# A change to a kernel

A Trainium2 kernel in raw Bass. Each change is traced through the code before it is run; then its result is given, and at the end why.

## The inputs

From the reference program:

~~~python
D_MODEL = 1024
BATCH = 1
SEQ = 256
DEPTH = 1
DEC_BATCH = 1
DEC_SEQ = 1024
PAST_LEN = 128
D_MIX = D_MODEL
CONV_W = D_MIX // 2
CONV_K = 3
N_HEADS = 4
V_DIM = (D_MIX // 2) // N_HEADS
QK_DIM = V_DIM // 2
QK_W = N_HEADS * QK_DIM
V_W = N_HEADS * V_DIM
N_GATES = 4
CHUNK = 128
N_EXPERTS = 16
EXPERT_FF = 1024
CAPACITY_FACTOR = 2
EPS = 1e-6
SPLITS = (CONV_W, 2 * CONV_W, 3 * CONV_W,
          3 * CONV_W + QK_W, 3 * CONV_W + 2 * QK_W,
          3 * CONV_W + 2 * QK_W + V_W, 3 * CONV_W + 2 * QK_W + 2 * V_W)
D_IN = 3 * CONV_W + 2 * QK_W + 2 * V_W + N_GATES * N_HEADS
kernel_name = "hybrid_conv_mlstm_ec_moe_encoder"
_drawn_inputs = setup_inputs
def setup_inputs(seed: int = 0) -> dict:
    key = jax.random.key(seed)
    ks = jax.random.split(key, 16)
    f32 = jnp.float32
    x_prompt = jax.random.normal(ks[0], (BATCH, SEQ, D_MODEL), f32)
    x_sample = jax.random.normal(ks[1], (DEC_BATCH, DEC_SEQ, D_MODEL), f32)
    norm1_g = 1.0 + 0.05 * jax.random.normal(ks[2], (DEPTH, D_MODEL), f32)
    w_in = jax.random.normal(ks[3], (DEPTH, D_MODEL, D_IN), f32) * D_MODEL ** -0.5
    conv_w = jax.random.normal(ks[4], (DEPTH, CONV_K, CONV_W), f32) * CONV_K ** -0.5
    i_bias = 0.1 * jax.random.normal(ks[5], (DEPTH, 2, N_HEADS), f32)
    f_bias = jnp.linspace(3.0, 6.0, N_HEADS, dtype=f32)[None, None, :] + \
        0.1 * jax.random.normal(ks[6], (DEPTH, 2, N_HEADS), f32)
    gate_bias = jnp.stack([i_bias[:, 0], f_bias[:, 0], i_bias[:, 1], f_bias[:, 1]], axis=1)
    head_norm_g = 1.0 + 0.05 * jax.random.normal(ks[7], (DEPTH, V_W), f32)
    w_out = jax.random.normal(ks[8], (DEPTH, D_MIX, D_MODEL), f32) * D_MIX ** -0.5
    norm2_g = 1.0 + 0.05 * jax.random.normal(ks[9], (DEPTH, D_MODEL), f32)
    w_router = jax.random.normal(ks[10], (DEPTH, D_MODEL, N_EXPERTS), f32) * D_MODEL ** -0.5
    w_gate = jax.random.normal(ks[11], (DEPTH, N_EXPERTS, D_MODEL, EXPERT_FF), f32) * D_MODEL ** -0.5
    w_up = jax.random.normal(ks[12], (DEPTH, N_EXPERTS, D_MODEL, EXPERT_FF), f32) * D_MODEL ** -0.5
    w_down = jax.random.normal(ks[13], (DEPTH, N_EXPERTS, EXPERT_FF, D_MODEL), f32) * EXPERT_FF ** -0.5
    final_g = 1.0 + 0.05 * jax.random.normal(ks[14], (D_MODEL,), f32)
    return {"x_prompt": x_prompt, "x_sample": x_sample, "norm1_g": norm1_g, "w_in": w_in,
            "conv_w": conv_w, "gate_bias": gate_bias, "head_norm_g": head_norm_g, "w_out": w_out,
            "norm2_g": norm2_g, "w_router": w_router, "w_gate": w_gate, "w_up": w_up,
            "w_down": w_down, "final_g": final_g}
def setup_inputs(seed=0):
    import zlib
    import numpy as np
    out = dict(_drawn_inputs(seed))
    spreads = {}
    factors = {'head_norm_g': 2.889, 'norm2_g': 3.206}
    for name, (base, spread) in spreads.items():
        noise = np.random.default_rng([zlib.crc32(name.encode()), seed]).standard_normal(out[name].shape)
        drawn = base * np.exp(spread * noise) if base else spread * noise
        out[name] = __import__('jax').numpy.asarray(drawn.astype(out[name].dtype))
    for name, factor in factors.items():
        out[name] = (out[name] * factor).astype(out[name].dtype)
    return out
~~~

## The kernel

This version passes the check below. Parts that the changes do not touch are left out, as marked.

~~~python
from contextlib import ExitStack
import concourse.bass as bass
from concourse import mybir
ALU = mybir.AluOpType
ACT = mybir.ActivationFunctionType
AX_X = mybir.AxisListType.X
F32 = mybir.dt.float32
F32R = mybir.dt.float32r
BF16 = mybir.dt.bfloat16
U32 = mybir.dt.uint32
P = 128
NEG = -1.0e30
# ... lines 13 to 19 left out
def hybrid_conv_mlstm_moe(nc, x_prompt, x_sample, norm1_g, w_in, conv_w, gate_bias, head_norm_g, w_out,
                          norm2_g, w_router, w_gate, w_up, w_down, final_g, y_prompt, y_sample):
    D = x_prompt.shape[2]
    SP_, SS_ = x_prompt.shape[1], x_sample.shape[1]
    T = SP_ + SS_
    KD = D // P
    NT = T // P
    NTP = SP_ // P
# ... lines 28 to 33 left out
    NE = w_gate.shape[1]
    FF = w_gate.shape[3]
    KF = FF // P
    CAPP, CAPS = 2 * SP_ // NE, 2 * SS_ // NE
    NC = CAPP + CAPS
# ... lines 39 to 46 left out
    y_chunk = [y_prompt[0, t * P:(t + 1) * P, :] for t in range(NTP)] + \
# ... lines 48 to 56 left out
    acc_d = nc.dram_tensor("acc_d", (T, D), F32).ap()
    tok_d = nc.dram_tensor("tok_d", (T, D), F32).ap()
    groups = [(0, SP_)] + [(SP_ + i * 512, 512) for i in range(SS_ // 512)]
    BATCHES = [(0, 2), (2, 6), (6, NT)]
# ... lines 61 to 64 left out
    CH = 256
# ... lines 66 to 71 left out
    for j, (kind, _, part) in enumerate(chunks):
# ... lines 73 to 86 left out
    staged = [i for i, g in enumerate(pgroups) if g[1] in ("k", "q", "v", "o", "gb")]
    stage_no = {i: s for s, i in enumerate(staged)}
    of_chunk = {j: [i for i, g in enumerate(pgroups) if g[0] == j] for j in range(-1, NCH)}
# ... lines 90 to 93 left out
    with out:
        def sem(name):
            return out.enter_context(nc.semaphore(name))
        def keep(name, shape, dt=F32):
            return out.enter_context(nc.sbuf_tensor(name, shape, dt))
        psum = out.enter_context(nc.psum_tensor("psum", [P, 8, 512], F32))
        ident = keep("ident", [P, P])
        colS = keep("colS", [P, 36, 40])
        zrow = keep("zrow", [ROWS, 1])
        aff = keep("aff", [P, NT, NE])
        logit_max = keep("logit_max", [P, NT, 4])
        HALF2, PROMPT = 32, 64
        SEL = PROMPT + NE
        AFF = keep("AFF", [SEL, SS_ // 2])
        GV = keep("GV", [SEL, P])
        GI = keep("GI", [SEL, P], U32)
        GIF = keep("GIF", [SEL, P])
        GV2 = keep("GV2", [NE, P])
        GI2 = keep("GI2", [NE, P])
# ... lines 113 to 118 stand in the diff
                for n, shape, dt in specs:
                    got[n] = s.enter_context(nc.sbuf_tensor(n, shape, dt))
                for part in inner:
                    with ExitStack() as t:
                        for n, shape, dt in part:
                            got[n] = t.enter_context(nc.sbuf_tensor(n, shape, dt))
            return got
        b = stage_buffers([
            ("hn_hi", [P, KD, T], F32R), ("hn_lo", [P, KD, T], F32R),
            ("wraw", [P, 2, KD, CH], F32), ("whi", [P, 2, KD, CH], F32R), ("wlo", [P, 2, KD, CH], F32R),
            ("stage", [P, NST, 512], F32),
            ("graw", [P, KD, 4 * H], F32), ("gbias", [P, 1], F32), ("cw", [P, 3, CW // P], F32),
            ("wg_hi", [P, KD, P], F32R), ("wg_lo", [P, KD, P], F32R), ("mst", [ROWS, NT], F32),
            ("st1", [P, 3, NT], F32)],
            [("xa", [P, NT, D], F32), ("g1", [P, D], F32), ("sq1", [P, D], F32)],
# ... lines 134 to 138 left out
        d = stage_buffers([
            ("woh", [P, KD, D], F32R), ("wol", [P, KD, D], F32R),
            ("masks", [P, 2, P], F32), ("hgb", [P, VW], F32), ("g2b", [P, D], F32), ("wr", [P, KD, NE], F32),
# ... lines 142 to 146 left out
            ("mix", [P, H, DV], F32), ("mxh", [P, 2, KD, P], F32R), ("mxl", [P, 2, KD, P], F32R),
            ("sm", [P, 2, 16], F32), ("ms", [P, 2, 3, H], F32), ("mt", [P, 2, 3, 1], F32)],
            [("woraw", [P, KD, D], F32)],
            [("xs", [P, 2, D], F32), ("x1", [P, 2, D], F32), ("tk", [P, 2, D], F32), ("tkT", [P, KD, P], F32),
             ("junk", [P, D], F32)])
        RAW, RING = 8, 6
        PIECE = KD * CH
# ... lines 154 to 166 stand in the diff
            "w_in0 w_in1 wg_hi wg_lo w_hi w_lo proj ev_act ev_dve st0 st1 st2 st3 "
            "soft rows_t rows_exp rows_nat rows_out colT_ps "
            "cst_in dcb_in col_done wo_in0 wo_in1 wo_hi wo_lo l1_0 l1_1 kT_ps wk_done u_ps st_upd st_out0 st_out1 "
            "ld0 ld1 ld_mix0 ld_mix1 ld_x0 ld_x1 padded masked qs_done s_ps x_done e_done sd_done num_ps "
            "den_done hb_done ht_done hsum og_done mix_done mixT_ps mxh_done mxl_done o_ps x1_done "
            "x1_out0 x1_out1 sum2 tk_done tk_out0 tk_out1 tkT_ps tkT_done "
# ... lines 173 to 179 stand in the diff
        ld_mix, ld_x = (S["ld_mix0"], S["ld_mix1"]), (S["ld_x0"], S["ld_x1"])
        wo_in, st_out = (S["wo_in0"], S["wo_in1"]), (S["st_out0"], S["st_out1"])
        x1_out, tk_out = (S["x1_out0"], S["x1_out1"]), (S["tk_out0"], S["tk_out1"])
        er = (S["er0"], S["er1"], S["er2"], S["er3"], S["er4"], S["er5"], S["er6"], S["er7"])
        f_in = (S["f_in0"], S["f_in1"], S["f_in2"], S["f_in3"], S["f_in4"])
        def barrier(eng, k):
            eng.drain().then_inc(S["bar"], 1)
            eng.wait_ge(S["bar"], 5 * k)
        def rows_of(row):
            return row.partition_broadcast(P).rearrange("p a n -> p (a n)")
        seqs = [(0, NTP), (NTP, NT)]
        fwd = list(range(NT))
        bwd = [c for lo, hi in seqs for c in range(hi - 1, lo - 1, -1)]
        starts = [lo for lo, _ in seqs]
        def natural(ap2, lo, hi):
            return ap2[:, lo * P:hi * P]
        def reverse(ap2, lo, hi):
            return ap2[:, hi * P - 1:lo * P - 1:-1] if lo else ap2[:, hi * P - 1::-1]
        ORDER = list(range(NTP, NT)) + list(range(NTP))
        NS = NT - NTP
        def tokens_of(n):
            return slice(ORDER[n] * P, (ORDER[n] + 1) * P)
# ... lines 202 to 204 left out
        NB = 12
        TOKEN_BANK, FIRST_BANKS = 7, (7, 6, 5)
        def raw_slot(s, j):
            return (4 * s + j) % RAW
        def raw_loads(s, j):
# ... lines 210 to 219 stand in the diff
            return psum[:, bank, 0:CH].rearrange("p (c j t) -> p c j t", c=2, j=4)
        block = out.enter_context(nc.Block())
        @block.sync
        def _(sp):
            for i, (lo, hi) in enumerate(BATCHES):
                for n in range(lo, hi):
                    sp.dma_start(b["xa"][:, n, :], x_chunk[n]).then_inc(x_in[i], 16)
                if i == 0:
                    sp.dma_start(b["g1"][:, :], rows_of(norm1_g)).then_inc(S["g1_in"], 16)
# ... lines 229 to 239 left out
            def load_state_step(i):
                if i == 0:
# ... lines 242 to 245 left out
                    with nc.allow_non_contiguous_dma(reason="decays by head"):
                        for half in range(2):
                            for dr in range(2):
                                for pr in range(2):
                                    r = 4 * dr + 2 * pr + half
                                    sp.dma_start(b["dcb"][64 * half:64 * half + 64, dr, pr, :],
                                                 decay_d[r:r + 1, :].partition_broadcast(64)
# ... lines 253 to 255 left out
                for dr, c in ((0, fwd[i]), (1, bwd[i])):
                    t = slice(c * P, (c + 1) * P)
# ... lines 258 to 272 left out
            barrier(sp, 1)
            def load_scan(n):
# ... lines 275 to 277 left out
                sp.dma_start(d["negm"][:, s, :, :], negm_d[:, t].partition_broadcast(P)).then_inc(ld[s], 16)
# ... lines 279 to 281 left out
                for half in range(2):
# ... lines 283 to 285 left out
                    sp.dma_start(d["inter"][rows, s, :, :], inter_d.rearrange("(r a) t -> a r t", a=2)[half, :, t]
                                 .partition_broadcast(64)).then_inc(ld[s], 16)
# ... lines 288 to 303 left out
            sp.dma_start(d["hgb"][:, :], rows_of(head_norm_g)).then_inc(S["cst_in"], 16)
            sp.dma_start(d["g2b"][:, :], rows_of(norm2_g)).then_inc(S["cst_in"], 16)
# ... lines 306 to 312 left out
            sp.wait_ge(S["wo_lo"], KD)
# ... lines 314 to 320 left out
            barrier(sp, 2)
            def load_weights(e, s, first=False):
                for j in range(NB):
                    if j >= RAW:
                        sp.wait_ge(S["elo"], NB * e + j - RAW + 1)
                    elif not first and j < 4:
                        sp.wait_ge(S["elo"], NB * e + j - 7)
                    elif not first:
                        sp.wait_ge(S["dn_ps"], 4 * e + j - 7)
                    raw = f["eraw"][:, raw_slot(s, j), :]
                    if j < 8:
                        w, i = (w_gate, w_up)[j % 2], j // 2
                        sp.dma_start(gate_up_tiles(raw), w[0, bass.ds(e, 1), :, i * CH:(i + 1) * CH]
                                     .rearrange("a (k p) n -> p (a k) n", p=P)).then_inc(er[raw_slot(s, j)], 16)
                    else:
                        q = j - 8
                        sp.dma_start(raw.rearrange("p (k n) -> p k n", k=2),
                                     w_down[0, bass.ds(e, 1), 2 * P * q:2 * P * (q + 1), :]
                                     .rearrange("a (k p) n -> p (a k) n", p=P)).then_inc(er[raw_slot(s, j)], 16)
            load_weights(0, 0, first=True)
            with sp.Fori(0, NE // 2 - 1) as g:
# ... lines 342 to 354 stand in the diff
            ch = Chain(pool, S["pool_ch"])
            ch(pool.memset(ident[:, :], 0.0))
            pool.affine_select(out=ident[:, :], in_=ident[:, :], compare_op=ALU.not_equal, fill=1.0, base=0,
                               pattern=[[-1, P]], channel_multiplier=1).then_inc(S["const"], 1)
            pool.memset(b["gbias"][:, :], 0.0).then_inc(S["zeroed"], 1)
            ch(pool.memset(zrow[:, :], 0.0))
# ... lines 361 to 363 left out
            for n in range(NT):
                pool.wait_ge(S["sumsq"], n + 1)
                pool.tensor_tensor(b["xa"][:, n, :], b["xa"][:, n, :], b["g1"][:, :], ALU.mult
# ... lines 367 to 371 left out
            def store_group(i):
                _, kind, part, m, t0, w = pgroups[i]
# ... lines 374 to 378 left out
                elif kind in ("v", "o"):
                    dst = (v_d if kind == "v" else o_d)[m * P:(m + 1) * P, part * CH:(part + 1) * CH]
# ... lines 381 to 383 left out
                if i == of_chunk[1][-1]:
                    pool.wait_ge(S["rows_nat"], 1)
                    pool.wait_ge(S["rows_exp"], 9)
                    with nc.allow_non_contiguous_dma(reason="one decay a chunk"):
                        for dr in range(2):
                            rows, dst = slice(32 * dr, 32 * dr + H), slice(4 * dr, 4 * dr + 4)
                            pool.dma_start(negm_d[dst, :], b["R"][rows, 4, :]).then_inc(S["rows_out"], 16)
                            pool.dma_start(inter_d[dst, :], b["R"][rows, 3, :]).then_inc(S["rows_out"], 16)
                            last = (P - 1, 0)[dr]
# ... lines 393 to 407 left out
            barrier(pool, 1)
            pool.memset(d["qz"][:, :, :, :], 0.0).then_inc(S["padded"], 1)
            ch(pool.memset(d["masks"][:, :, :], 0.0))
            ch(pool.affine_select(out=d["masks"][:, 0, :], in_=d["masks"][:, 0, :], compare_op=ALU.is_ge, fill=NEG,
                                  base=0, pattern=[[1, P]], channel_multiplier=-1))
            pool.affine_select(out=d["masks"][:, 1, :], in_=d["masks"][:, 1, :], compare_op=ALU.is_ge, fill=NEG,
                               base=0, pattern=[[-1, P]], channel_multiplier=1).then_inc(S["masked"], 1)
# ... lines 415 to 430 left out
            for n in range(NT + 1):
                if n + 1 < NT:
                    scale_queries(n + 1)
                if n >= 1:
# ... lines 435 to 437 left out
                    pool.dma_start(acc_d[t, :], d["x1"][:, m % 2, :]).then_inc(x1_out[m % 2], 16)
# ... lines 439 to 443 left out
            barrier(pool, 2)
# ... lines 445 to 447 left out
            acc_quarters = acc_d.rearrange("t (j n) -> (t j) n", j=4)
            def settle():
                pool.sem_inc(S["settled"], 1)
            def gather(e, copied):
                pool.tensor_copy(f["idx"][:, 0, :], IDX[:, bass.ds(e, 1), :].rearrange("p a n -> p (a n)")
                                 ).then_inc(S["idx_cp"], 1)
                pool.wait_ge(S["idx_cp"], copied + 1)
                settle()
                pool.indirect_dma_start(f["xg"][:, :], None, tok_d,
                                        bass.IndirectOffsetOnAxis(ap=f["idx"][:, 0, 0:1], axis=0)
                                        ).then_inc(S["gath"], 16)
                pool.indirect_dma_start(f["xgp"][:, :], None, tok_quarters,
                                        bass.IndirectOffsetOnAxis(ap=f["idx"][:, 0, 1:2], axis=0)
                                        ).then_inc(S["gath"], 16)
            def scatter(e):
                pool.wait_ge(S["y_done"], e + 1)
                settle()
                pool.indirect_dma_start(acc_d, bass.IndirectOffsetOnAxis(ap=f["idx"][:, 1, 0:1], axis=0),
                                        f["yt"][:, :], None, compute_op=ALU.add).then_inc(S["scat"], 16)
                pool.indirect_dma_start(acc_quarters, bass.IndirectOffsetOnAxis(ap=f["idx"][:, 1, 1:2], axis=0),
                                        f["yp"][:, :], None, compute_op=ALU.add).then_inc(S["scat"], 16)
            pool.wait_ge(S["sel_done"], 1)
            settle()
            gather(0, 0)
            def expert(e, first=False, last=False):
                if not last:
                    pool.wait_ge(S["exT_ps"], 3 * e + 3)
                    settle()
                    gather(e + 1, 1 + 3 * e)
                if first:
                    pool.wait_ge(S["sel_done"], 2)
                else:
                    scatter(e - 1)
                    pool.wait_ge(S["scat"], 32 * e)
                settle()
                pool.tensor_copy(f["idx"][:, 1, :], IDX[:, bass.ds(e, 1), :].rearrange("p a n -> p (a n)")
                                 ).then_inc(S["idx_cp"], 1)
                pool.tensor_copy(f["gcol"][:, :], GC[:, bass.ds(e, 1), :].rearrange("p a n -> p (a n)")
                                 ).then_inc(S["idx_cp"], 1)
                pool.wait_ge(S["idx_cp"], 1 + 3 * e + (2 if last else 3))
            expert(0, first=True)
            with pool.Fori(0, NE // 2 - 1) as g:
# ... lines 490 to 498 stand in the diff
            def tokens_high(n):
                act.wait_ge(S["xT_ps"], n + 1)
                act.activation(b["hn_hi"][:, :, n * P:(n + 1) * P], psum[:, 2 * (n % 3):2 * (n % 3) + 2, :]
                               .rearrange("p a (k t) -> p (a k) t", k=4), ACT.Copy).then_inc(S["hn_hi"], 1)
            for lo, hi in BATCHES:
                act.wait_ge(x_in[BATCHES.index((lo, hi))], 16 * (hi - lo))
                for n in range(lo, hi):
                    if n >= 1:
                        act.wait_ge(S["sumsq"], n)
                    act.activation(b["sq1"][:, :], b["xa"][:, n, :], ACT.Square, scale=D ** -0.5,
                                   accum_out=b["st1"][:, 0, n:n + 1]).then_inc(S["sumsq"], 1)
                if lo == 0:
                    for n in range(lo, hi):
                        tokens_high(n)
                elif hi < NT:
                    act.wait_ge(S["small_in"], 16 * 8)
                    act.wait_ge(S["zeroed"], 3)
                    for row, g in ((0, 0), (32, 2), (64, 1), (96, 3)):
                        w = act.activation(b["wg_hi"][:, :, row:row + H], b["graw"][:, :, g * H:(g + 1) * H], ACT.Copy)
                    w.then_inc(S["wg_hi"], 1)
            for n in range(BATCHES[0][1], NT):
                tokens_high(n)
            def split_high(j):
# ... lines 522 to 524 left out
                act.activation(b["whi"][:, j % 2, :, :], b["wraw"][:, j % 2, :, :], ACT.Copy).then_inc(S["w_hi"], 1)
            split_high(0)
            for j in range(-1, NCH):
                if 0 <= j < NCH - 1:
                    split_high(j + 1)
                for i in of_chunk[j]:
                    _, kind, part, m, t0, w = pgroups[i]
# ... lines 532 to 565 left out
                if j == 0:
                    act.wait_ge(S["zeroed"], 4)
                    for k, (q, src, scale) in enumerate(((1, b["GA"], 1.0), (3, b["LI"], 1.0), (2, b["LF"], -1.0))):
                        act.wait_ge(S["rows_t"], k + 1)
                        act.activation(b["R"][0:H, q, :], src[0:H, :], ACT.Exp, scale=scale).then_inc(S["rows_exp"], 1)
                        for lo, hi in seqs:
                            act.activation(reverse(b["R"][32:32 + H, q, :], lo, hi), natural(src[32:32 + H, :], lo, hi),
                                           ACT.Exp, scale=scale).then_inc(S["rows_exp"], 1)
# ... lines 574 to 580 left out
            barrier(act, 1)
# ... lines 582 to 586 left out
            def out_high(h):
                act.wait_ge(wo_in[h], 16)
                for k in range(4 * h, 4 * h + 4):
                    act.activation(d["woh"][:, k, :], d["woraw"][:, k, :], ACT.Copy).then_inc(S["wo_hi"], 1)
            exponentials(0)
            out_high(0)
            for n in range(NT + 2):
                if n < NT:
# ... lines 595 to 606 left out
                    for h in range(H):
                        i = act.activation(d["junkh"][:, h, :], d["ht"][:, h, :], ACT.Square, scale=DV ** -0.5,
                                           accum_out=d["ms"][:, n % 2, 0, h:h + 1])
# ... lines 610 to 615 left out
                    act.activation(d["mxh"][:, n % 2, 0:4, :], d["cvs"][:, n % 2, :, :], ACT.Copy
                                   ).then_inc(S["mxh_done"], 1)
                if n >= 2:
# ... lines 619 to 621 left out
                    act.activation(d["tkT"][:, :, :], psum[:, 1:3, :].rearrange("p a (k t) -> p (a k) t", k=4),
                                   ACT.Copy).then_inc(S["tkT_done"], 1)
                if n >= 2:
                    m = n - 2
                    act.wait_ge(S["lgmax"], m + 1)
                    act.activation(aff[:, m, :], psum[:, 3, 0:NE], ACT.Exp, bias=logit_max[:, m, 0:1],
                                   accum_out=logit_max[:, m, 1:2]).then_inc(S["exps"], 1)
                if 1 <= n <= NT:
# ... lines 630 to 633 left out
                    act.activation(d["junk"][:, :], d["x1"][:, m % 2, :], ACT.Square, scale=D ** -0.5,
                                   accum_out=d["mt"][:, m % 2, 0, :]).then_inc(S["sum2"], 1)
                if n < NT:
                    act.wait_ge(S["mixT_ps"], n + 1)
                    act.activation(d["mxh"][:, n % 2, 4:8, :], psum[:, 5, :].rearrange("p (k t) -> p k t", k=4),
                                   ACT.Copy).then_inc(S["mxh_done"], 1)
            barrier(act, 2)
            def high(e, s, h3, j, first=False):
# ... lines 642 to 644 left out
                elif not first and j < 2:
                    act.wait_ge(S["gu_ps"], 8 * e)
                elif not first:
                    act.wait_ge(S["dn_ps"], 4 * e + j - 5)
                act.activation(f["ehi"][:, j % RING, :], f["eraw"][:, raw_slot(s, j), :], ACT.Copy
# ... lines 650 to 669 stand in the diff
                tokens_high(0, 0, g, FIRST_BANKS[g])
            narrow_tokens(0, 0)
            def expert(e, s, h3, first=False, last=False):
                def ahead(j):
                    if not last:
                        high(e + 1, 1 - s, h3 + 3 * s, j)
                if not first:
                    y_out(e - 1)
                high(e, s, h3, 5, first)
                for p in range(4):
# ... lines 680 to 687 left out
                    act.activation(f["hc"][:, 2 * p:2 * p + 2, 0, :], f["hid"][:, 2 * p:2 * p + 2, 0:CAPS], ACT.Copy
                                   ).then_inc(S["hc_hi"], 1)
                    act.activation(f["hbf"][:, 2 * p:2 * p + 2, :], f["hid"][:, 2 * p:2 * p + 2, 0:CAPS], ACT.Copy
                                   ).then_inc(S["hb_bf"], 1)
                    if p < 3:
                        high(e, s, h3, 2 * p + 7)
                        if not last:
# ... lines 695 to 700 stand in the diff
                    ahead(j)
            expert(0, 0, 0, first=True)
            with act.Fori(0, NE // 2 - 1) as g:
# ... lines 704 to 717 stand in the diff
            def inverse_root(r, v, t):
                ch(dve.tensor_scalar(v, v, EPS, None, ALU.add))
                ch(dve.tensor_scalar(r.bitcast(U32), v.bitcast(U32), -0.5, float(0x5f3759df), ALU.mult, ALU.add))
                c = 1.0
                for _ in range(3):
                    ch(dve.tensor_tensor(t, r, r, ALU.mult))
                    ch(dve.tensor_tensor(t, t, v, ALU.mult))
                    ch(dve.scalar_tensor_tensor(r, t, -3.0 * c * c, r, ALU.add, ALU.mult))
                    c = -2.0 * c ** 3
                ch(dve.tensor_scalar(r, r, 1.0 / c, None, ALU.mult))
            def tokens_low(n):
                dve.wait_ge(S["hn_hi"], n + 1)
                dve.tensor_tensor(b["hn_lo"][:, :, n * P:(n + 1) * P], psum[:, 2 * (n % 3):2 * (n % 3) + 2, :]
                                  .rearrange("p a (k t) -> p (a k) t", k=4),
                                  b["hn_hi"][:, :, n * P:(n + 1) * P].bitcast(F32), ALU.subtract
                                  ).then_inc(S["hn_lo"], 1)
            for lo, hi in BATCHES:
                dve.wait_ge(S["sumsq"], hi)
                inverse_root(b["st1"][:, 1, lo:hi], b["st1"][:, 0, lo:hi], b["st1"][:, 2, lo:hi])
                for n in range(lo, hi):
                    dve.wait_ge(S["xg_done"], n + 1)
                    dve.tensor_scalar(b["xa"][:, n, :], b["xa"][:, n, :], b["st1"][:, 1, n:n + 1], None, ALU.mult
                                      ).then_inc(S["xn_done"], 1)
                if 0 < lo and hi < NT:
                    dve.wait_ge(S["wg_hi"], 1)
                    for row, g in ((0, 0), (32, 2), (64, 1), (96, 3)):
                        w = dve.tensor_tensor(b["wg_lo"][:, :, row:row + H], b["graw"][:, :, g * H:(g + 1) * H],
                                              b["wg_hi"][:, :, row:row + H].bitcast(F32), ALU.subtract)
                    w.then_inc(S["wg_lo"], 1)
                if hi < NT:
                    for n in range(lo, hi):
                        tokens_low(n)
            for n in range(*BATCHES[-1]):
                tokens_low(n)
            def split_low(j):
                dve.wait_ge(S["w_hi"], j + 1)
                dve.tensor_tensor(b["wlo"][:, j % 2, :, :], b["wraw"][:, j % 2, :, :],
                                  b["whi"][:, j % 2, :, :].bitcast(F32), ALU.subtract).then_inc(S["w_lo"], 1)
# ... lines 756 to 759 left out
            def gate_rows():
# ... lines 761 to 787 left out
                dve.tensor_tensor(by_chunk(b["GA"]), by_chunk(b["LI"]), ends, ALU.subtract).then_inc(S["rows_t"], 1)
# ... lines 789 to 799 left out
                dve.tensor_tensor(b["LF"][:, :], b["LF"][:, :], b["MM"][:, :], ALU.add).then_inc(S["rows_t"], 1)
# ... lines 801 to 832 left out
            for j in range(-1, NCH):
# ... lines 834 to 847 left out
                for i in of_chunk[j]:
# ... lines 849 to 852 left out
                    _, kind, part, m, t0, w = pgroups[i]
# ... lines 854 to 878 left out
            barrier(dve, 1)
# ... lines 880 to 891 left out
            def residual(n, h):
# ... lines 893 to 898 left out
                dve.tensor_tensor(d["x1"][:, n % 2, 512 * h:512 * h + 512], psum[:, 6 + h, :],
                                  d["xs"][:, n % 2, 512 * h:512 * h + 512], ALU.add).then_inc(S["x1_done"], 1)
# ... lines 901 to 920 left out
            def out_low(h):
                for k in range(4 * h, 4 * h + 4):
                    dve.wait_ge(S["wo_hi"], k + 1)
                    dve.tensor_tensor(d["wol"][:, k, :], d["woraw"][:, k, :], d["woh"][:, k, :].bitcast(F32),
                                      ALU.subtract).then_inc(S["wo_lo"], 1)
# ... lines 926 to 929 left out
            for n in range(NT + 2):
# ... lines 931 to 988 left out
                if n < NT:
                    dve.wait_ge(S["mxh_done"], 2 * n + 2)
                    dve.tensor_tensor(d["mxl"][:, s, 4:8, :], psum[:, 5, :].rearrange("p (k t) -> p k t", k=4),
                                      d["mxh"][:, s, 4:8, :].bitcast(F32), ALU.subtract).then_inc(S["mxl_done"], 1)
                if 1 <= n <= NT:
# ... lines 994 to 998 left out
                    inverse_root(d["mt"][:, q, 1, :], d["mt"][:, q, 0, :], d["mt"][:, q, 2, :])
# ... lines 1000 to 1002 left out
                    dve.scalar_tensor_tensor(d["tk"][:, q, :], d["x1"][:, q, :], d["mt"][:, q, 1, :], d["g2b"][:, :],
                                             ALU.mult, ALU.mult).then_inc(S["tk_done"], 1)
                if n == NT:
                    choose(both_halves, half, CAPS, 4, 8)
                if n >= 2:
                    m = n - 2
                    dve.wait_ge(S["exps"], m + 1)
                    ch(dve.reciprocal(logit_max[:, m, 2:3], logit_max[:, m, 1:2]))
                    dve.tensor_scalar(aff[:, m, :], aff[:, m, :], logit_max[:, m, 2:3], None, ALU.mult
                                      ).then_inc(S["aff_done"], 1)
            barrier(dve, 2)
            choose(both_halves, half, CAPS, 8, CAPS // 8)
            dve.tensor_copy(GIF[0:NE, :], GI[0:NE, :])
            dve.tensor_copy(GV2[:, :], GV[HALF2:HALF2 + NE, ::-1])
            ch(dve.tensor_scalar(GI2[:, :], GI[HALF2:HALF2 + NE, ::-1], float(half), None, ALU.add))
            dve.tensor_tensor(from_first[:, :], GV[0:NE, :], GV2[:, :], ALU.is_ge)
            ch(dve.tensor_tensor(GIF[0:NE, :], GIF[0:NE, :], GI2[:, :], ALU.subtract))
            ch(dve.tensor_tensor(GV[0:NE, :], GV[0:NE, :], GV2[:, :], ALU.max))
            ch(dve.tensor_tensor(GIF[0:NE, :], GIF[0:NE, :], from_first[:, :], ALU.mult))
            dve.scalar_tensor_tensor(GIF[0:NE, :], GIF[0:NE, :], float(SP_), GI2[:, :], ALU.add, ALU.add
                                     ).then_inc(S["topk"], 1)
            dve.wait_ge(S["affT_ps"], 2)
            ch(dve.tensor_copy(AFF[PROMPT:SEL, 0:SP_], psum[0:NE, 1, 0:SP_]))
            choose(slice(PROMPT, SEL), SP_, CAPP, 0, CAPP // 8)
            dve.tensor_copy(GV[PROMPT:SEL, CAPP:P].rearrange("p (a n) -> p a n", n=CAPP),
                            GV[PROMPT:SEL, 0:CAPP].rearrange("p (a n) -> p a n", a=1).to_broadcast([NE, 3, CAPP]))
            for j in range(4):
                i = dve.tensor_scalar(GIF[PROMPT:SEL, CAPP * j:CAPP * (j + 1)], GI[PROMPT:SEL, 0:CAPP], 4.0, float(j),
                                      ALU.mult, ALU.add)
            i.then_inc(S["topk"], 1)
            def by_expert(t2):
                return t2.rearrange("p (a n) -> p n a", n=PROMPT)[:, 0:NE, :]
            dve.wait_ge(S["selT_ps"], 1)
# ... lines 1036 to 1049 stand in the diff
                base = 2 * (i % 2)
                both = psum[:, base:base + 2, 0:2 * NC].rearrange("p a (t n) -> p a n t", t=2)
                dve.tensor_reduce(f["gu"][:, (i // 2) % 2, i % 2, :, :], both, AX_X, ALU.add).then_inc(S["gu_add"], 1)
            def hidden(e, p, first):
                dve.wait_ge(S["sg_done"], 4 * e + p + 1)
                if not first:
                    dve.wait_ge(S["dn_ps"], 4 * e + p - 3)
                dve.tensor_tensor(f["hid"][:, 2 * p:2 * p + 2, :], f["sg"][:, :, :], f["gu"][:, p % 2, :, 1, :], ALU.mult
                                  ).then_inc(S["hid_done"], 1)
            def hidden_low(e, p):
                dve.wait_ge(S["hc_hi"], 4 * e + p + 1)
                dve.tensor_tensor(f["hc"][:, 2 * p:2 * p + 2, 1, :], f["hid"][:, 2 * p:2 * p + 2, 0:CAPS],
                                  f["hc"][:, 2 * p:2 * p + 2, 0, :].bitcast(F32), ALU.subtract
# ... lines 1063 to 1069 left out
            def expert(e, s, first=False, last=False):
                for p in range(4):
# ... lines 1072 to 1074 left out
                    else:
                        hidden_low(e, p - 1)
                        low(e, s, 2 * p + 4)
                        if p < 3 and not last:
# ... lines 1079 to 1082 left out
                    if p == 3 and not last:
# ... lines 1084 to 1086 left out
                if not last:
                    for j in range(5):
                        low(e + 1, 1 - s, j)
            expert(0, 0, first=True)
            with dve.Fori(0, NE // 2 - 1) as g:
# ... lines 1092 to 1106 stand in the diff
            def transpose_tokens(n):
                pe.wait_ge(S["xn_done"], n + 1)
                if n >= 3:
                    pe.wait_ge(S["hn_lo"], n - 2)
                for k in range(KD):
# ... lines 1112 to 1136 left out
            for n in range(BATCHES[1][1]):
                transpose_tokens(n)
            for i, (j, kind, part, m, t0, w) in enumerate(pgroups):
# ... lines 1140 to 1186 left out
            barrier(pe, 1)
# ... lines 1188 to 1270 left out
            barrier(pe, 2)
# ... lines 1272 to 1274 left out
            def token_columns(e, g, bank):
# ... lines 1276 to 1282 left out
                tr.then_inc(S["exT_ps"], 1)
            def products(o, j, c, x, xb):
                hi = gate_up_tiles(f["ehi"][:, j % RING, :])
                lo = gate_up_tiles(f["elo"][:, j % RING, :])
                for k in range(KD):
                    pe.matmul(o[:, 0:2 * NC], hi[:, k, c], x[:, k, :, :].rearrange("p a t -> p (a t)"),
                              start=(k == 0), stop=False, skip_group_check=True)
                for k in range(KD):
                    mm = pe.matmul(o[:, NC:2 * NC], lo[:, k, c], xb[:, k, :], start=False, stop=(k == KD - 1),
                                   skip_group_check=True)
                return mm
            def down(e, s, q):
                j = 8 + q
                pe.wait_ge(S["elo"], NB * e + j + 1)
                pe.wait_ge(S["hc_lo"], 4 * e + q + 1)
                pe.wait_ge(S["hb_bf"], 4 * e + q + 1)
                for kk in range(2):
                    k = 2 * q + kk
                    for h in range(2):
                        c = slice(kk * D + 512 * h, kk * D + 512 * h + 512)
# ... lines 1303 to 1305 left out
                        pe.matmul(o, f["hbf"][:, k, :], f["elo"][:, j % RING, c], start=False, stop=(k == KF - 1))
                for kk in range(2):
                    k = 2 * q + kk
                    for i in range(4):
                        c = slice(kk * D + CH * i, kk * D + CH * (i + 1))
                        mm = pe.matmul(psum[CAPP * i:CAPP * (i + 1), 6, 0:CH], f["hid"][:, k, CAPS:NC],
                                       f["eraw"][:, raw_slot(s, j), c], start=(k == 0), stop=(k == KF - 1))
                mm.then_inc(S["dn_ps"], 1)
            for g in range(3):
                token_columns(0, g, FIRST_BANKS[g])
            def expert(e, s, first=False, last=False):
                pe.wait_ge(S["xc_lo"], 3 * e + 3)
                pe.wait_ge(S["xb_done"], e + 1)
                for p in range(4):
                    pe.wait_ge(S["elo"], NB * e + 2 * p + 2)
                    for m in range(2):
                        i = 2 * p + m
# ... lines 1323 to 1329 stand in the diff
                if not first:
                    pe.wait_ge(S["y_done"], e)
                for q in range(4):
                    down(e, s, q)
            expert(0, 0, first=True)
            with pe.Fori(0, NE // 2 - 1) as g:
# ... lines 1336 to 1342 stand in the diff
    import numpy as _np
    import concourse.bacc as _bacc
    from concourse import mybir as _mybir
    from concourse.bass_utils import run_bass_kernel_spmd as _run
    nc = _bacc.Bacc("TRN2", target_bir_lowering=False, num_devices=1)
# ... lines 1348 to 1352 left out
    outs = [("y_prompt", inputs["x_prompt"].shape), ("y_sample", inputs["x_sample"].shape)]
# ... lines 1354 to 1357 left out
    return tuple(r.results[0][f"out_{name}_dram"] for name, _ in outs)
~~~

## The check

Each version is built for the chip and then run in the instruction-level simulator with its race detector on. The run must end, and the outputs must be finite and agree with the reference within bounds. A version can fail by a data race, a semaphore race, a deadlock, NaN or inf, wrong values, a read of memory that it has not written, or a refusal by the build. The simulator fills memory that was never written with NaN and refuses most reads of bytes that still belong to an earlier tile.

## Change 1, to the kernel above

~~~diff
--- before.py
+++ after.py
@@ -113,6 +113,7 @@
         from_first = keep("from_first", [NE, P])
         GC = keep("GC", [P, NE, 2])
         IDX = keep("IDX", [P, NE, 2], U32)
+        last_idx = keep("last_idx", [P, 1], U32)
         def stage_buffers(specs, *inner):
             got = {}
             with ExitStack() as s:
@@ -154,13 +155,26 @@
         f = stage_buffers([
             ("eraw", [P, RAW, PIECE], F32), ("ehi", [P, RING, PIECE], F32R), ("elo", [P, RING, PIECE], BF16),
             ("xg", [P, D], F32), ("xgp", [P, CH], F32),
-            ("xc", [P, 2, KD, 2, NC], F32R), ("xb", [P, 2, KD, NC], BF16),
+            ("xc1", [P, KD, 2, NC], F32R), ("xb", [P, 2, KD, NC], BF16),
             ("gu", [P, 2, 2, 2, NC], F32), ("sg", [P, 2, NC], F32), ("hid", [P, KF, NC], F32),
             ("hc", [P, KF, 2, CAPS], F32R), ("hbf", [P, KF, CAPS], BF16),
             ("yt", [P, D], F32), ("yp", [P, CH], F32),
-            ("idx", [P, 2, 2], U32), ("gcol", [P, 2], F32)])
-        z = stage_buffers([("fx", [P, NT, D], F32), ("fq", [P, D], F32), ("gf", [P, D], F32),
-                           ("fs", [P, 4, NT], F32)])
+            ("idx", [P, 2, 2], U32), ("gcol", [P, 2], F32)],
+            [("xc0", [P, KD, 2, NC], F32R)],
+            [("spare", [P, KD * 2 * NC], F32)])
+        xc = (f["xc0"], f["xc1"])
+        spare = f["spare"]
+        same_token = spare[:, 2 * D:2 * D + P]
+        fs = spare[:, 2 * D + P:2 * D + P + 3 * NT].rearrange("p (a n) -> p a n", a=3)
+        fl = spare[:, 2 * D + 2 * P:2 * D + 2 * P + 8].rearrange("p (a n) -> p a n", a=4)
+        gains = colS[:, :, :].rearrange("p a c -> p (a c)")
+        gf, gfq = gains[:, 0:D], gains[:, D:D + CH]
+        FINAL = [0, 1, 8, 9, 2, 3, 4, 5, 6, 7]
+        FINAL_BATCHES = [(0, 4), (4, NT)]
+        def final_tile(n):
+            if n < 8:
+                return f["eraw"][:, n // 2, D * (n % 2):D * (n % 2) + D]
+            return spare[:, D * (n - 8):D * (n - 8) + D]
         S = {n: sem("s_" + n) for n in (
             "bar act_ch dve_ch pool_ch "
             "x_in0 x_in1 x_in2 g1_in xg_done const zeroed small_in sumsq xn_done xT_ps hn_hi hn_lo "
@@ -173,7 +187,7 @@
             "lg_ps lgmax exps aff_done affT_ps topk selT_ps sel_done "
             "er0 er1 er2 er3 er4 er5 er6 er7 ehi elo idx_cp gath exT_ps xc_hi xc_lo xb_done "
             "gu_ps gu_add sg_done hid_done hc_hi hc_lo hb_bf dn_ps y_done scat settled "
-            "gf_in f_in0 f_in1 f_in2 f_in3 f_in4 f_sum f_y f_out").split()}
+            "gf_in f_in0 f_in1 f_in2 f_in3 f_in4 f_sum f_y f_out f_gath f_same f_row f_sq f_quart f_done f_set").split()}
         x_in = (S["x_in0"], S["x_in1"], S["x_in2"])
         w_ind, stg = (S["w_in0"], S["w_in1"]), (S["st0"], S["st1"], S["st2"], S["st3"])
         l1, ld = (S["l1_0"], S["l1_1"]), (S["ld0"], S["ld1"])
@@ -210,10 +224,10 @@
             return (4 * s + j) // RAW + s
         def gate_up_tiles(t2):
             return t2.rearrange("p (k n) -> p k n", k=KD)
-        def token_slots(xc, g):
+        def token_slots(x, g):
             if g < 2:
-                return xc[:, 4 * g:4 * g + 4, 0:CAPS]
-            return xc[:, :, CAPS:NC].rearrange("p (j c) t -> p c j t", c=2)
+                return x[:, 4 * g:4 * g + 4, 0:CAPS]
+            return x[:, :, CAPS:NC].rearrange("p (j c) t -> p c j t", c=2)
         def token_psum(bank, g):
             if g < 2:
                 return psum[:, bank, :].rearrange("p (k t) -> p k t", k=4)
@@ -342,13 +356,18 @@
                 load_weights(2 * g + 1, 1)
                 load_weights(2 * g + 2, 0)
             load_weights(NE - 1, 1)
-            barrier(sp, 3)
-            sp.dma_start(z["gf"][:, :], rows_of(final_g.rearrange("(a d) -> a d", a=1))).then_inc(S["gf_in"], 16)
-            for n in range(NT):
-                sp.dma_start(z["fx"][:, n, :], acc_d[n * P:(n + 1) * P, :]).then_inc(f_in[n // 2], 16)
-            for n in range(NT):
-                sp.wait_ge(S["f_y"], n + 1)
-                sp.dma_start(y_chunk[n], z["fx"][:, n, :]).then_inc(S["f_out"], 16)
+            sp.dma_start(gf, rows_of(final_g.rearrange("(a d) -> a d", a=1))).then_inc(S["gf_in"], 16)
+            for j in range(4):
+                sp.dma_start(gfq[32 * j:32 * j + 32, :], final_g.rearrange("(a d) -> a d", a=1)[:, CH * j:CH * (j + 1)]
+                             .partition_broadcast(32).rearrange("p a n -> p (a n)")).then_inc(S["gf_in"], 16)
+            sp.wait_ge(S["scat"], 32 * (NE - 1))
+            for k, n in enumerate(FINAL):
+                if n < 8:
+                    sp.wait_ge(S["elo"], NB * (NE - 1) + 4 + n // 2 + 1)
+                sp.dma_start(final_tile(n), acc_d[n * P:(n + 1) * P, :]).then_inc(f_in[k // 2], 16)
+            for k, n in enumerate(FINAL):
+                sp.wait_ge(S["f_y"], k + 1)
+                sp.dma_start(y_chunk[n], final_tile(n)).then_inc(S["f_out"], 16)
             sp.wait_ge(S["f_out"], 16 * NT)
         @block.gpsimd
         def _(pool):
@@ -490,9 +509,32 @@
                 expert(2 * g + 1)
                 expert(2 * g + 2)
             expert(NE - 1, last=True)
-            scatter(NE - 1)
-            pool.wait_ge(S["scat"], 32 * NE)
-            barrier(pool, 3)
+            pool.wait_ge(S["exT_ps"], 3 * NE)
+            settle()
+            pool.indirect_dma_start(f["xg"][:, :], None, acc_d, bass.IndirectOffsetOnAxis(ap=f["idx"][:, 1, 0:1], axis=0)
+                                    ).then_inc(S["f_gath"], 16)
+            pool.indirect_dma_start(f["xgp"][:, :], None, acc_quarters,
+                                    bass.IndirectOffsetOnAxis(ap=f["idx"][:, 1, 1:2], axis=0)
+                                    ).then_inc(S["f_gath"], 16)
+            ch(pool.memset(same_token, 0.0))
+            m4 = same_token.rearrange("p (a t) -> p a t", a=4)
+            for j in range(4):
+                i = pool.affine_select(out=m4, in_=m4, compare_op=ALU.not_equal, fill=1.0, base=-32 * j,
+                                       pattern=[[0, 4], [-1, 32]], channel_multiplier=1)
+                if j < 3:
+                    ch(i)
+            i.then_inc(S["f_same"], 1)
+            y_quarters = y_prompt[0].rearrange("t (j n) -> (t j) n", j=4)
+            pool.wait_ge(S["f_out"], 16 * NT)
+            pool.wait_ge(S["f_done"], 1)
+            settle()
+            pool.indirect_dma_start(y_sample[0], bass.IndirectOffsetOnAxis(ap=last_idx[:, 0:1], axis=0),
+                                    f["yt"][:, :], None).then_inc(S["f_set"], 16)
+            pool.wait_ge(S["f_done"], 2)
+            settle()
+            pool.indirect_dma_start(y_quarters, bass.IndirectOffsetOnAxis(ap=f["idx"][:, 1, 1:2], axis=0),
+                                    f["yp"][:, :], None).then_inc(S["f_set"], 16)
+            pool.wait_ge(S["f_set"], 32)
         @block.scalar
         def _(act):
             ch = Chain(act, S["act_ch"])
@@ -650,20 +692,27 @@
                                ).then_inc(S["ehi"], 1)
             def narrow_tokens(e, s):
                 act.wait_ge(S["xc_hi"], 3 * e + 3)
-                act.activation(f["xb"][:, s, :, :], f["xc"][:, s, :, 0, :].bitcast(F32), ACT.Copy
+                act.activation(f["xb"][:, s, :, :], xc[s][:, :, 0, :].bitcast(F32), ACT.Copy
                                ).then_inc(S["xb_done"], 1)
             def tokens_high(e, s, g, bank):
                 act.wait_ge(S["exT_ps"], 3 * e + g + 1)
-                act.activation(token_slots(f["xc"][:, s, :, 0, :], g), token_psum(bank, g), ACT.Copy
+                act.activation(token_slots(xc[s][:, :, 0, :], g), token_psum(bank, g), ACT.Copy
                                ).then_inc(S["xc_hi"], 1)
-            def y_out(e, last=False):
+            def y_out(e):
                 act.wait_ge(S["dn_ps"], 4 * e + 4)
-                act.wait_ge(S["idx_cp"], 1 + 3 * e + (2 if last else 3))
+                act.wait_ge(S["idx_cp"], 1 + 3 * e + 3)
                 for h in range(2):
                     act.activation(f["yt"][:, 512 * h:512 * h + 512], psum[:, 4 + h, :], ACT.Copy,
                                    scale=f["gcol"][:, 0:1])
                 act.activation(f["yp"][:, :], psum[:, 6, 0:CH], ACT.Copy, scale=f["gcol"][:, 1:2]
                                ).then_inc(S["y_done"], 1)
+            def final_sums(k0, k1):
+                for k in range(k0, k1):
+                    act.wait_ge(f_in[k // 2], 32)
+                    if k >= 1:
+                        act.wait_ge(S["f_sum"], k)
+                    act.activation(f["yt"][:, :], final_tile(FINAL[k]), ACT.Square, scale=D ** -0.5,
+                                   accum_out=fs[:, 0, k:k + 1]).then_inc(S["f_sum"], 1)
             for j in range(5):
                 high(0, 0, 0, j, True)
             for g in range(3):
@@ -695,6 +744,8 @@
                             tokens_high(e + 1, 1 - s, p, TOKEN_BANK)
                             if p == 2:
                                 narrow_tokens(e + 1, 1 - s)
+                        elif p == 2:
+                            final_sums(*FINAL_BATCHES[0])
                     else:
                         ahead(1)
                 for j in range(2, 5):
@@ -704,14 +755,13 @@
                 expert(2 * g + 1, 1, 3 * g)
                 expert(2 * g + 2, 0, 3 * g + 3)
             expert(NE - 1, 1, 3 * (NE // 2 - 1), last=True)
-            y_out(NE - 1, last=True)
-            barrier(act, 3)
-            for n in range(NT):
-                act.wait_ge(f_in[n // 2], 16 * 2)
-                if n >= 1:
-                    act.wait_ge(S["f_sum"], n)
-                act.activation(z["fq"][:, :], z["fx"][:, n, :], ACT.Square, scale=D ** -0.5,
-                               accum_out=z["fs"][:, 0, n:n + 1]).then_inc(S["f_sum"], 1)
+            final_sums(*FINAL_BATCHES[1])
+            act.wait_ge(S["f_row"], 1)
+            act.activation(psum[:, 2, 0:CH], f["yp"][:, :], ACT.Square, scale=D ** -0.5, accum_out=fl[:, 3, 0:1]
+                           ).then_inc(S["f_sq"], 1)
+            act.wait_ge(S["f_row"], 3)
+            act.activation(psum[:, 0:2, :].rearrange("p a n -> p (a n)"), f["yt"][:, :], ACT.Square, scale=D ** -0.5,
+                           accum_out=fl[:, 0, 0:1]).then_inc(S["f_sq"], 1)
         @block.vector
         def _(dve):
             ch = Chain(dve, S["dve_ch"])
@@ -1036,14 +1086,16 @@
             dve.tensor_copy(IDX[:, :, :], by_expert(psum[:, 5, 0:2 * PROMPT])).then_inc(S["sel_done"], 1)
             dve.wait_ge(S["selT_ps"], 2)
             dve.tensor_copy(GC[:, :, :], by_expert(psum[:, 4, 0:2 * PROMPT])).then_inc(S["sel_done"], 1)
+            dve.wait_ge(S["sel_done"], 1)
+            dve.tensor_scalar(last_idx[:, :], IDX[:, NE - 1, 0:1], -float(SP_), None, ALU.add)
             def low(e, s, j):
                 dve.wait_ge(S["ehi"], NB * e + j + 1)
                 dve.tensor_tensor(f["elo"][:, j % RING, :], f["eraw"][:, raw_slot(s, j), :],
                                   f["ehi"][:, j % RING, :].bitcast(F32), ALU.subtract).then_inc(S["elo"], 1)
             def tokens_low(e, s, g, bank):
                 dve.wait_ge(S["xc_hi"], 3 * e + g + 1)
-                dve.tensor_tensor(token_slots(f["xc"][:, s, :, 1, :], g), token_psum(bank, g),
-                                  token_slots(f["xc"][:, s, :, 0, :], g).bitcast(F32), ALU.subtract
+                dve.tensor_tensor(token_slots(xc[s][:, :, 1, :], g), token_psum(bank, g),
+                                  token_slots(xc[s][:, :, 0, :], g).bitcast(F32), ALU.subtract
                                   ).then_inc(S["xc_lo"], 1)
             def sum_up(e, i):
                 dve.wait_ge(S["gu_ps"], 8 * e + i + 1)
@@ -1092,15 +1144,30 @@
                 expert(2 * g + 1, 1)
                 expert(2 * g + 2, 0)
             expert(NE - 1, 1, last=True)
-            barrier(dve, 3)
-            dve.wait_ge(S["gf_in"], 16)
-            for n in range(NT):
-                if n in [lo for lo, _ in BATCHES]:
-                    c = slice(*[batch for batch in BATCHES if batch[0] == n][0])
-                    dve.wait_ge(S["f_sum"], c.stop)
-                    inverse_root(z["fs"][:, 1, c], z["fs"][:, 0, c], z["fs"][:, 2, c])
-                dve.scalar_tensor_tensor(z["fx"][:, n, :], z["fx"][:, n, :], z["fs"][:, 1, n:n + 1], z["gf"][:, :],
-                                         ALU.mult, ALU.mult).then_inc(S["f_y"], 1)
+            dve.wait_ge(S["gf_in"], 16 * 5)
+            for k0, k1 in FINAL_BATCHES:
+                dve.wait_ge(S["f_sum"], k1)
+                inverse_root(fs[:, 1, k0:k1], fs[:, 0, k0:k1], fs[:, 2, k0:k1])
+                for k in range(k0, k1):
+                    y = final_tile(FINAL[k])
+                    dve.scalar_tensor_tensor(y, y, fs[:, 1, k:k + 1], gf, ALU.mult, ALU.mult).then_inc(S["f_y"], 1)
+            dve.wait_ge(S["dn_ps"], 4 * NE)
+            dve.wait_ge(S["idx_cp"], 3 * NE)
+            dve.wait_ge(S["f_gath"], 32)
+            dve.scalar_tensor_tensor(f["yp"][:, :], psum[:, 6, 0:CH], f["gcol"][:, 1:2], f["xgp"][:, :],
+                                     ALU.mult, ALU.add).then_inc(S["f_row"], 1)
+            for h in range(2):
+                c = slice(512 * h, 512 * h + 512)
+                dve.scalar_tensor_tensor(f["yt"][:, c], psum[:, 4 + h, :], f["gcol"][:, 0:1], f["xg"][:, c],
+                                         ALU.mult, ALU.add).then_inc(S["f_row"], 1)
+            dve.wait_ge(S["f_quart"], 1)
+            ch(dve.tensor_copy(fl[:, 0, 1:2], psum[:, 7, 0:1]))
+            dve.wait_ge(S["f_sq"], 2)
+            inverse_root(fl[:, 1, :], fl[:, 0, :], fl[:, 2, :])
+            dve.scalar_tensor_tensor(f["yt"][:, :], f["yt"][:, :], fl[:, 1, 0:1], gf, ALU.mult, ALU.mult
+                                     ).then_inc(S["f_done"], 1)
+            dve.scalar_tensor_tensor(f["yp"][:, :], f["yp"][:, :], fl[:, 1, 1:2], gfq, ALU.mult, ALU.mult
+                                     ).then_inc(S["f_done"], 1)
         @block.tensor
         def _(pe):
             pe.wait_ge(S["const"], 1)
@@ -1323,7 +1390,7 @@
                         pe.wait_ge(S["gu_add"], 8 * e + i + 1)
                         for a in range(2):
                             mm = products(psum[:, 2 * (i % 2) + a, :], 2 * p + a, slice(m * P, (m + 1) * P),
-                                          f["xc"][:, s, :, :, :], f["xb"][:, s, :, :])
+                                          xc[s][:, :, :, :], f["xb"][:, s, :, :])
                         mm.then_inc(S["gu_ps"], 1)
                         if i in (1, 4, 6) and not last:
                             token_columns(e + 1, (1, 4, 6).index(i), TOKEN_BANK)
@@ -1336,7 +1403,9 @@
                 expert(2 * g + 1, 1)
                 expert(2 * g + 2, 0)
             expert(NE - 1, 1, last=True)
-            barrier(pe, 3)
+            pe.wait_ge(S["f_same"], 1)
+            pe.wait_ge(S["f_sq"], 1)
+            pe.matmul(psum[:, 7, 0:1], same_token, fl[:, 3, 0:1], start=True, stop=True).then_inc(S["f_quart"], 1)
 _INS = ['x_prompt', 'x_sample', 'norm1_g', 'w_in', 'conv_w', 'gate_bias', 'head_norm_g', 'w_out', 'norm2_g',
         'w_router', 'w_gate', 'w_up', 'w_down', 'final_g']
 def kernel(**inputs):
~~~

### Trace

1. Hunks in order.
- `last_idx` [P,1] U32 is added.
- `xc` splits into `xc1` and an inner `xc0`; `spare` [P, KD*2*NC] F32 overlays `xc0`. `z` goes. `gf`, `gfq` are views of `colS`; `final_tile` maps chunks 0–7 to `eraw` slots 0–3 and chunks 8, 9 to `spare`.
- Seven semaphores are added.
- sp: barrier 3 goes; gains, loads after `scat`, stores.
- pool: last scatter goes; gathers from `acc_d`, `same_token`, then indirect stores to `y_sample` and `y_quarters`.
- act: `final_sums`, then squares into PSUM banks 0–2.
- dve: `last_idx`, final scaling, last expert's rows.
- pe: one matmul into bank 7.

2. Sizes. SP_=256, SS_=1024, NE=16, so CAPP=32, CAPS=128, NC=160. `spare` holds 8*2*160=2560 floats. Views: tiles 0..2047, `same_token` 2048..2175, `fs` 2176..2205 (3*10), `fl` 2304..2311. All fit and are disjoint. `gains` is 36*40=1440 floats; `gf` 0..1023 and `gfq` 1024..1279 fit. Total SBUF falls by no stage `z`, and `last_idx` adds one small tensor. How `stage_buffers` nests `inner` is printed: each part is entered and closed in turn, so `xc0` and `spare` start at the same address.

3. Is `xc0` dead when chunks 8, 9 load? Expert e uses s=e%2; expert 15 uses s=1, `xc1`. Expert 14 reads `xc0`. sp waits `S["scat"]` >= 32*15=480. Those increments come from scatters 0..14, and `scatter(14)` waits `y_done` >= 15, which act adds after `dn_ps` >= 60, i.e. after expert 14's down products, later in PE order than its gate and up products. Each MATMUL completes in order. Narrow reads of `xc0` by act for expert 14 precede `y_out(14)` on act, and dve `tokens_low` for 14 precedes PE's `xc_lo` wait. Closed.

4. Do loads of `acc_d` see all scatters but the last? `scat` >= 480 can be met only by all 30 scatters, since no scatter 15 exists. Scatter 14 is issued in `expert(15, last=True)`, with `wait_ge(S["scat"], 32 * e)` =480. Closed.

5. `eraw` slots. raw_slot(1, j)=(4+j)%8: j=4→0, 5→1, 6→2, 7→3, and j=8..11→4..7. Tile n sits in slot n//2, waiting `elo` >= 180+4+n//2+1: n=0 needs 185, dve done with j=4 in slot 0. n=6, 7 need 188, j=7, slot 3. `elo` j follows `ehi` j, so act's read is done too. Do the raw loads of j=0..3 in slots 4..7 and j=8..11 in 4..7 avoid slots 0–3? Yes. PE's raw reads are `raw_slot(s, j)` for j=8..11, slots 4..7. PIECE=8*256=2048=2*D, fitting two chunks. Closed.

6. Can sp deadlock? FINAL = 0,1,8,9,2,...: sp waits for elo 185, 185, then 186. dve's `low` 2p+4 runs in expert 15 with no need of the final loads. act calls `final_sums(0,4)` at p==2 in expert 15, inside the expert. It waits `f_in0` (chunks 0,1) and `f_in1` (8,9) at 32 each. Chunks 8, 9 need no extra wait beyond `scat` 480. `scat` 480 needs pool `scatter(14)` needing `y_done` 15, given by act's `y_out(14)` at the start of `expert(15)`. Order on act holds. elo 185 (j=4) is produced from `low(e, s, 4)`, issued in dve expert(14)'s tail `for j in range(5)`. Act's high j=4 is in `ahead(4)` of expert 14. No cycle.

7. `f["yt"]` as a junk target of `final_sums` at expert 15, while scatter 14 reads `yt`. Act waits `f_in0` >= 32, loads issued after sp saw `scat` 480. Ordering goes scatter → sp → load → act. Closed. `f["yt"]` successive writes wait `f_sum` k. The first call's k=0 follows `y_out(14)` writes to `yt`; those are ordered through `y_done`, pool, `scat`. Closed.

8. `fs` accumulators at spare 2176.. against `xc0` bytes: act's write to `fs` comes after `f_in0`, which follows `scat` 480. `same_token` is memset by pool after `exT_ps` >= 48 and its own earlier `scat` 480 wait, in `expert(15)`. `fl` is written by act later. All ordered after expert 14's reads. Does `ahead`/`tokens_high` for a 16th expert write `xc0`? `not last` blocks it.

9. `colS` gains. sp's `dma_start(gf` has no wait beyond sp's own order: it comes after `load_weights(NE - 1, 1)`. `colS` users are in stages before barrier 2 (gate columns in the scan); sp passed `barrier(sp, 2)`. Is `colS` read after it, e.g. for the selection? Lines 1272–1274 and 1188–1270 are left out; nothing printed shows use after barrier 2. `aff` and `AFF` serve selection.

10. `f_gath` gathers. `xg` is overwritten after `exT_ps` >= 48, expert 15's token transposes read. `xgp` likewise. Source `acc_d` after scat 480. Index `f["idx"][:, 1, :]` was copied for expert 15 and waited by `idx_cp`: `1 + 45 + 2`=48. Total: gather(0) one, 15 gathers more, 32 copies = 48, so dve's `wait_ge(S["idx_cp"], 3 * NE)` =48 is right.

11. Act no longer runs `y_out(15)`; dve does `yp = psum6*gcol1 + xgp`. `yp` earlier reader scatter 14 is done: dve waits `f_gath` 32, after pool's 480. `yt` write by dve waits `f_sum` 10 from the batches, so act's junk writes are done. PSUM banks 4–6 are read after `dn_ps` 64. One PSUM input each, legal. `gcol` covered by `idx_cp`.

12. Do the `sum_up` banks clash with act's later squares? Act writes bank 2 `psum[:, 2, 0:CH]` after `f_row` 1, later than dve's `dn_ps` 64 wait; all gate/up work is over. Banks 0,1 after `f_row` 3. dve reads banks 6, then 4, 5, then 7. PE writes bank 7 after `f_sq` 1; dve reads bank 7 after `f_quart`. Act's [P,1024] fp32 output spans two banks; the Trainium skill page "Advanced Engine Details and Errata" says reads of multiple banks by one instruction are allowed, and the passing code reads `psum[:, 2*(n%3):..., :]` on act. The ScalarE page gives a 4K PSUM free-dim limit, and 1024 elements is 4 KiB. No printed rule forbids it.

13. The quarter rows. Partition 32*i + t holds quarter i of token t: PSUM partitions CAPP*i:.... `same_token[p, (a t)]` is 1 where p - 32j - t == 0 for any a: expression base -32j + p - t, fill where equal zero. So partitions p≡t mod 32. Sum over p of same_token[p, m]*sq[p] gives the token total. `fl[:, 3, 0:1]` scale D^-0.5 on each quarter: sums to the mean square. Correct. affine_select iterations chained except the last, signalled. The matmul with F32 operands, K=128, N=1; `f_same` and `f_sq` 1 waited.

14. `inverse_root(fl[:, 1, :], fl[:, 0, :], fl[:, 2, :])`. `fl` is rearranged `(a n) -> a n`, a=4, n=2. fl[:,0,0] is from act (`f_sq` 2), fl[:,0,1] from dve copy. Semaphore `f_sq` 2: two increments by act, in order. `f_sq` 1 for PE is met only by the first. `r.bitcast(U32)` on a view is used as before. Is the `ch` copy waited for? `ch` covers it: Chain waits on its own increments. `fl` row 3 column 0 is disjoint.

15. `yt` in place: dve's `f_row` writes read by act; dve's final write waits `f_sq` 2, after act's read. dve's own read of `yt` after its `f_row` writes: `f_sq` 2 implies `f_row` 3. `yp`: `f_row` 1 then `f_sq`. Closed. `fl[:, 1, 0:1]` read after `ch` in `inverse_root`. For the batches, `fs` reads are the same as before.

16. Do dve in-place writes to tiles race with act's squares? `f_sum` k1 gates. dve's `f_y` count k+1 matches sp's order by FINAL. Stores of chunks wait. `f_in` pairs: k//2, each 32. sp's wait of `f_out` 160 and pool's of the same. The two pool stores follow, overwriting rows of expert 15's tokens.

17. Indices. `last_idx` = IDX[:, 15, 0] - 256, U32 input and output, fp32 arithmetic exact for values 256..1279. It reads IDX after `sel_done` >= 1 wait; the increment order on dve makes this the first copy. Is the write to `last_idx` waited by pool? dve's completion is in order; pool waits `f_done` 1, incremented by a much later dve instruction. The op itself has no increment. In-order completion on a FIFO engine with intervening chained waits covers it. `y_sample[0]` has rows 0..1023; offset 0 with a `[0]` view of [1,1024,1024]. `y_quarters` from `y_prompt[0]` indices 4*t+j, 0..1023, as in `acc_quarters`, whose sample rows are not touched. Good. Indirect scatters name unique rows: top-k indices within an expert are unique.

18. Duplicate concern: tokens chosen by expert 15 have other experts' sums in `acc_d`; `xg` brings them and dve adds. Unchosen tokens come straight. The stale store of a chosen row is ordered before by `f_out` 160.

19. `settle()` and `settled`: pool increments, no printed wait changed. Barriers: all five `barrier(…, 3)` are removed: sp, pool, act, dve, pe. The barrier's drain cleared nothing needed beyond; every waiter has its own semaphore. Semaphore count: about 130 named; 7 added.

20. Does `gfq` with `partition_broadcast(32)` match quarter j rows on partitions 32j..? Yes, columns CH*j. `gf_in` total is 5*16=80, waited. The `z` names are all replaced.

21. PE bank 7: earlier use by `token_columns` for expert 15 in TOKEN_BANK, read by act/dve before `xc_lo` 48, long past. dve `tokens_low` done. Act's `narrow_tokens` reads `xc1`, fine.

22. The forecast is a pass. The riskiest access is the overlay of `spare` on `xc0` during expert 15, closed by `sp.wait_ge(S["scat"], 32 * (NE - 1))` and pool's matching 480. The residual risks are the left-out users of `colS` after barrier 2 and the unsignalled `last_idx` write.

Verdict before the run: it passes the check (chance of passing: 73 in 100).

### Result

The version passed the check. It also gave the right result on a Trainium2 chip.

## Why change 1 passed

A near version failed with a data race:

~~~text
PsumBankConflict: PSUM bank conflict (core 0): PE WRITE(psum) and the earlier DVE READ(psum) both use PSUM bank 5, partitions 0-31, and nothing orders them: the earlier instruction is DVE instruction #862 and engine PE is only synchronized with DVE instructions through #861.
Prior Instruction I-3775 : DVE TensorScalarPtr out=[dt.uint32@last_idx_set:[[1, 128], [1, 1]]] in=[dt.float32@psum_set+2575:[[4096, 128], [1, 1]], -256] op0=AluOpType.add reverse0=False op1=AluOpType.bypass reverse1=False apply_transpose=False is_tensor_scalar_addr=False is_scalar_tensor_tensor=False is_tensor_tensor_scan=False negate_second_output=False 
[cut]
~~~

From that version to this one:

~~~diff
--- before.py
+++ after.py
@@ -1085,7 +1085,8 @@
             dve.wait_ge(S["selT_ps"], 1)
             dve.tensor_copy(IDX[:, :, :], by_expert(psum[:, 5, 0:2 * PROMPT])).then_inc(S["sel_done"], 1)
-            dve.tensor_scalar(last_idx[:, :], psum[:, 5, NE - 1:NE], -float(SP_), None, ALU.add)
             dve.wait_ge(S["selT_ps"], 2)
             dve.tensor_copy(GC[:, :, :], by_expert(psum[:, 4, 0:2 * PROMPT])).then_inc(S["sel_done"], 1)
+            dve.wait_ge(S["sel_done"], 1)
+            dve.tensor_scalar(last_idx[:, :], IDX[:, NE - 1, 0:1], -float(SP_), None, ALU.add)
             def low(e, s, j):
                 dve.wait_ge(S["ehi"], NB * e + j + 1)
@@ -1161,5 +1162,5 @@
                                          ALU.mult, ALU.add).then_inc(S["f_row"], 1)
             dve.wait_ge(S["f_quart"], 1)
-            dve.tensor_copy(fl[:, 0, 1:2], psum[:, 7, 0:1])
+            ch(dve.tensor_copy(fl[:, 0, 1:2], psum[:, 7, 0:1]))
             dve.wait_ge(S["f_sq"], 2)
             inverse_root(fl[:, 1, :], fl[:, 0, :], fl[:, 2, :])
~~~

The easiest place to break was the added `last_idx` computation. It now reads SBUF, `IDX[:, NE - 1, 0:1]`, after `dve.wait_ge(S["sel_done"], 1)`. Only the first of the two vector-engine increments, on the `IDX` copy, can meet that wait first, so the same-engine read after write is ordered.

The near version read `psum[:, 5, NE - 1:NE]` in an instruction without an increment, placed after the `IDX` copy that carries `sel_done`. The message names that read as DVE instruction #862 (I-3775) and says that PE was synchronized only through #861, which is likely the `IDX` copy. The PE write is likely `token_columns(0, 2, 5)`: `FIRST_BANKS` is (7, 6, 5), and the gather before it waits only for `sel_done` 1. Its body is left out.

The deciding rule is in the message: two engines' accesses to one PSUM bank and partitions must be ordered. The PSUM page gives it for the chip, per bank and quadrant. After the edit the last printed selection read of bank 5 is the signalled copy.

`last_idx` itself reaches Pool through the much later `f_done`. The overlay of `spare` on `xc0` holds through `sp.wait_ge(S["scat"], 32 * (NE - 1))`, which is 480 and needs all 30 scatters of experts 0 to 14.

The trace in hindsight. The forecast was right. One remark in step 2 is false, without effect on the verdict: removing `z` does not lower the SBUF total. `stage_buffers` closes its stack before it returns, so the stages overlay one another, and `z`, at about 48 KiB a partition, was smaller than stage `f`. The kept tensors only grow by `last_idx`. Steps 3, 4 and 17 carried it: the 480 count protects the overlay, and `last_idx` reads `IDX` after `sel_done` 1. Step 17 did not ask what a bank 5 read at that place would have met, so the near fault's risk was closed only by implication.

Step 9 rested on left-out lines for `colS`, and step 12 found no rule for the two-bank ScalarE write. The pass and the right chip result settle both for this kernel, as well as the unsignalled `last_idx` write that step 22 left open. Step 2 formed no full SBUF total; the build accepted the layout.

To carry over. When a change adds a PSUM read after the instruction whose semaphore releases that bank, check that the release covers the new read too. Reading the SBUF copy instead, after a wait on that copy's semaphore, keeps the bank's release unchanged.
